# mLSTM and stick-breaking mixers, MLP and three-branch attention on 512 tokens

A Trainium2 kernel in Tile, and a series of changes to it. Each change is traced through the code, then its result is given.

The kernel runs one token block of 512 rows through a first mixer, an MLP and a three-branch attention block; most projections use float32r operands split into a rounded part and a remainder. `Weights` streams packed weight blocks from HBM through three raw and four split slots, and the matmuls write eight PSUM banks handed out in turn by `ring`. In the attention block the loop over pairs `p`, branches, heads and row blocks emits scores, flips and mixes, while `Filler` weaves projections and queued jobs between those steps. The vector and scalar engines evacuate PSUM, and together with GPSIMD they normalize and gate the results. Semaphores and slot reuse are derived from the order in which the code emits reads and writes, so the emission order of fill work decides which tile gets a slot first.

## The inputs

The reference program's inputs, by name, type and shape:

~~~text
x: float32 [1, 512, 1024]
norm_mix_g: float32 [1, 1024]
w_in: float32 [1, 1024, 8208]
b_if: float32 [1, 16]
b_gate: float32 [1, 2048]
conv_w: float32 [1, 4, 1024]
mlstm_norm_g: float32 [1, 1024]
sb_q_norm_g: float32 [1, 128]
sb_k_norm_g: float32 [1, 128]
w_out: float32 [1, 1024, 1024]
norm_mlp_g: float32 [1, 1024]
w_up: float32 [1, 1024, 4096]
w_down: float32 [1, 4096, 1024]
pre_norm_gain_2: float32 [1, 1024]
post_norm_gain_2: float32 [1, 1024]
rel_bias_table_2: float32 [32, 16]
nsa_w_in_2: float32 [1, 1024, 5680]
nsa_w_out_2: float32 [1, 1024, 1024]
nsa_cmp_k_pos_2: float32 [1, 32, 64]
nsa_cmp_k_w1_2: float32 [1, 2048, 256]
nsa_cmp_k_w2_2: float32 [1, 256, 64]
nsa_cmp_v_pos_2: float32 [1, 32, 64]
nsa_cmp_v_w1_2: float32 [1, 2048, 256]
nsa_cmp_v_w2_2: float32 [1, 256, 64]
ret_w_in_2: float32 [0, 1024, 6144]
ret_w_out_2: float32 [0, 2048, 1024]
ret_gn_gain_2: float32 [0, 2048]
~~~

## The kernel

This version passes the check below. Parts that the changes do not touch are left out, as marked.

~~~python
from contextlib import ExitStack
import numpy as np
import concourse.bass as bass
import concourse.tile as tile
from concourse import mybir
from concourse._compat import with_exitstack
F32 = mybir.dt.float32
F32R = mybir.dt.float32r
AF = mybir.ActivationFunctionType
OP = mybir.AluOpType
AX = mybir.AxisListType
PSUM = bass.MemoryType.PSUM
T = 512
D = 1024
KT = 8
EPS = 1e-6
NEG = -1e30
LOOKAHEAD = 3
FILL = 2100.0
LAG = 2
TAIL = 2
ZB = 5
MLAG = 2
COOL = 4
WARM = 12
SH = 2
FH = 2
POOL_FROM = 142
QB = 16
ENTER = 6
DLY = 3
NUMS = 3
LATE = 2
P_GMIX, P_GMLP, P_GPRE, P_GML, P_BGA, P_BGB = 0, 8, 16, 24, 32, 40
P_CONV, P_SBQ, P_SBK, P_BIF, P_POSK, P_POSV = 48, 80, 81, 82, 83, 115
NPRM = 147
C_ID, C_OH, C_OHC, C_MASKC, C_MASKR, C_VALID = 0, 128, 512, 1024, 1040, 1424
NCST = 1425
WIDTH = {"u": 544, "h": 512, "v": 560}
# ... lines 40 to 47 left out
    def pair(j):
        return [("p", "w_in", q_b + 256 * j, k_b + 256 * j, k) for k in range(4)]
    def gates(m):
        return [("t", "w_in", c + 128 * m) for c in (o_a, g_a, g_b)]
# ... lines 52 to 66 left out
    def keys(g):
        return [("k", "nsa_w_in", k_s + 64 * g, k_w + 64 * g)]
    def queries(half):
        return [("t", "nsa_w_in", 512 * half + 128 * m) for m in range(4)]
    def zs(p):
        return [("t", "nsa_w_in", z0 + 1024 * b + 128 * p) for b in ((1, 2, 0) if p % 2 == 0 and p else (0, 1, 2))]
# ... lines 73 to 114 left out
    def bucket(dist):
        n = np.maximum(dist, 0)
        nf = np.maximum(n, 1).astype(np.float32)
        large = 16 + (np.log(nf / np.float32(16)) / np.float32(np.log(8.0)) * np.float32(16)).astype(np.int32)
        return np.where(n < 16, n, np.minimum(large, 31))
# ... lines 120 to 131 left out
class Weights:
    def __init__(self, nc, pool, src):
        self.nc, self.pool, self.src = nc, pool, src
        self.width = [WIDTH.get(e[0], 1024) for e in weight_plan()]
        self.n = src.shape[0]
        self.loaded = 0
        self.used = 0
        self.ready = []
    def _load(self):
        nc = self.nc
        n = self.width[self.loaded]
        raw = self.pool.tile([128, 1024], F32, name="wr", tag="wr", bufs=3)[:, 0:n]
        nc.sync.dma_start(raw, self.src[self.loaded][:, 0:n])
        hi = self.pool.tile([128, 1024], F32R, name="wh", tag="wh", bufs=4)[:, 0:n]
        lo = self.pool.tile([128, 1024], F32R, name="wl", tag="wl", bufs=4)[:, 0:n]
# ... lines 147 to 151 left out
    def ahead(self, n=LOOKAHEAD):
        while self.loaded < min(self.used + n, self.n):
            self._load()
    def next(self, ahead=LOOKAHEAD + 1):
        self.ahead(ahead)
        self.used += 1
        return self.ready.pop(0)
class Filler:
    def __init__(self):
        self.work = []
        self.debt = 0.0
        self.left = 0.0
        self.jobs = []
        self.blocked = False
        self.ticks = 0
    def add(self, gen, cost):
        self.work.append(gen)
        self.left += cost
        return gen
    def _step(self):
        try:
            ns = next(self.work[0])
        except StopIteration:
            self.work.pop(0)
            return True
        self.blocked = ns is None
        if ns is None:
            return False
        self.debt -= ns
        self.left -= ns
        return True
    def soon(self, ready, job):
        self.jobs.append((ready, job))
    def _job(self, force=False):
        for i, (ready, job) in enumerate(self.jobs):
            if ready():
                self.jobs.pop(i)
                ns = job()
                self.debt -= ns
                return True
        return False
    def run(self, ns):
# ... lines 194 to 199 left out
        if not self.work:
            self.debt = 0.0
    def finish(self, gen=None):
        while self.work and (gen is None or gen in self.work):
            if not self._step():
                self.ticks += 4
                assert self._job()
        while gen is None and self.jobs:
            self.ticks += 2
            assert self._job()
        self.debt = min(self.debt, 0.0)
def emit(gen):
    for _ in gen:
        pass
@with_exitstack
def tile_blocks(ctx, tc, x, xt, wts, prm, cst, table, post_g, w2k, w2v, out):
    nc = tc.nc
    v, s, g, pe, sy = nc.vector, nc.scalar, nc.gpsimd, nc.tensor, nc.sync
    glob = ctx.enter_context(tc.tile_pool(name="glob", bufs=1))
    dram = ctx.enter_context(tc.tile_pool(name="dram", bufs=1, space=bass.MemoryType.DRAM))
    W = Weights(nc, glob, wts)
    banks = ctx.enter_context(tc.tile_pool(name="banks", bufs=1, space=PSUM))
    def ring(*ids):
        turn = [0]
        def take():
            i = ids[turn[0] % len(ids)]
            turn[0] += 1
            return banks.tile([128, T], F32, name=f"b{i}", tag=f"b{i}", bufs=1)
        return take
    pr = glob.tile([128, NPRM], F32, name="pr")
    sy.dma_start(pr, prm)
    ident = glob.tile([128, 128], F32, name="ident")
    ones = glob.tile([128, 128], F32, name="ones")
    v.memset(ones, 1.0)
    warm = glob.tile([128, 128], F32, name="warm", tag="dg", bufs=2)
# ... lines 235 to 238 left out
    mhalf = glob.tile([128, 32], F32, name="mhalf")
    v.memset(mhalf, -0.5)
    def col(base, k, rows=128):
        return pr[0:rows, base + k:base + k + 1]
    def small(shape, name, bufs=2):
        return glob.tile(shape, F32, name=name, tag=name, bufs=bufs)
    def ts(out_, in_, s1, s2=None, op0=OP.mult, op1=None, eng=None):
        if s2 is None:
            (eng or v).tensor_scalar(out_, in_, s1, None, op0)
        else:
            (eng or v).tensor_scalar(out_, in_, s1, s2, op0, op1)
    def stt(out_, a, sc, b, op0, op1):
        v.scalar_tensor_tensor(out_, a, sc, b, op0, op1)
    def tt(out_, a, b, op=OP.mult, eng=None):
        (eng or v).tensor_tensor(out_, a, b, op)
    def hi_lo(hi, lo, src, hi_in=None, scale=None):
        if scale is None:
            s.copy(hi, src)
            tt(lo, src, hi.bitcast(F32), OP.subtract)
        else:
            s.activation(hi, src, AF.Identity, scale=scale)
            stt(lo, src, scale, hi.bitcast(F32), OP.mult, OP.subtract)
    def rsqrt_mean(ssq, n, name, cols):
        m = small([128, cols], name + "m")
        ts(m, ssq, 1.0 / n, EPS, OP.mult, OP.add)
        r = small([128, cols], name + "r")
        tt(r, m, mhalf[:, 0:cols], OP.pow, eng=g)
        return r
    def row_broadcast(psum, r, name, scale=None):
        ps = psum()
        for tb in range(4):
            dg = glob.tile([128, 128], F32, name="dg", tag="dg", bufs=2)
            ts(dg, ident, r[:, tb:tb + 1])
            pe.matmul(ps[:, 128 * tb:128 * tb + 128], ones, dg, start=True, stop=True)
        o = glob.tile([128, T], F32, name=name, tag="rb", bufs=1)
        s.copy(o, ps)
        return o
    def act_tiles(kt):
        h = glob.tile([128, T], F32R, name=f"ah{kt}", tag="ah", bufs=8)
        l = glob.tile([128, T], F32R, name=f"al{kt}", tag="al", bufs=8)
        return h, l
    def gen_t(psum, acts, evac, w=None, m=128):
        wh, wl = w if w is not None else W.next()
        ps = psum()
# ... lines 283 to 293 left out
        yield 650.0
    def proj_t(psum, acts, w=None, m=128):
        got = []
        emit(gen_t(psum, acts, got.append, w, m))
        return got[0]
    def gen_n(psum, acts, evac, tail=1, w=512):
        n = len(acts) // 2
        ps = [psum() for _ in range(4)]
        held = []
        for k2 in range(n):
            wh, wl = W.next()
            if k2 < n - tail:
                order = [(k2, wh, wl, k, tb) for k in range(2) for tb in range(4)]
            else:
                held.append((k2, wh, wl))
                if k2 < n - 1:
                    continue
                order = [(*w, k, tb) for tb in range(4) for w in held for k in range(2)]
            for kk, wh, wl, k, tb in order:
                ah, al = acts[2 * kk + k]
                tsl = slice(128 * tb, 128 * tb + 128)
                a = wh[:, w * k:w * k + w]
                b = wl[:, w * k:w * k + w]
                o = ps[tb][:, 0:w]
                end = kk == n - 1 and k == 1
                pe.matmul(o, ah[:, tsl], a, start=(kk == 0 and k == 0), stop=False)
                pe.matmul(o, ah[:, tsl], b, start=False, stop=False)
                W.last = pe.matmul(o, al[:, tsl], a, start=False, stop=end)
                if end:
                    evac(tb, ps[tb])
                yield 650.0
    def proj_n(psum, acts, tail=1):
        got = {}
        emit(gen_n(psum, acts, got.__setitem__, tail))
        return [got[tb] for tb in range(4)]
# ... lines 329 to 338 left out
    def first_mixer():
        with tc.tile_pool(name="pa", bufs=1) as pa:
            pj, sc, mx, tp, av = ring(0, 1, 2, 3), ring(4), ring(5), ring(6), ring(7)
            acts = []
            for kt in range(KT):
                xk = pa.tile([128, T], F32, name="xk", tag="w2", bufs=2)
# ... lines 345 to 353 left out
            xn = glob.tile([128, 4, D], F32, name="xn", tag="xbig")
# ... lines 355 to 358 left out
            ha = glob.tile([128, 8, T], F32, name="ha", tag="xbig")
            with tc.tile_pool(name="pm", bufs=1) as pm:
                VA = pm.tile([128, 4, 8, 130], F32, name="VA")
                v.memset(VA[:, :, :, 128:129], 1.0)
                gt = pm.tile([128, 4, 40], F32, name="gt")
                v.memset(gt, 0.0)
                def values(h0, n, w):
                    def evac(tb, ps):
                        s.activation(VA[:, tb, h0:h0 + n, 0:128],
                                     ps[:, 0:128 * n].rearrange("p (a b) -> p a b", a=n), AF.Identity,
                                     scale=rs[:, tb:tb + 1])
                        if w > 128 * n:
                            s.activation(gt[:, tb, :].rearrange("p (a b) -> p a b", b=8)[:, 0:5:4, :],
                                         ps[:, 128 * n:128 * n + 16].rearrange("p (a b) -> p a b", a=2),
                                         AF.Identity, scale=rs[:, tb:tb + 1])
                    emit(gen_n(pj, acts, evac, w=w))
# ... lines 375 to 380 left out
                gi = pa.tile([40, T], F32, name="gi", tag="w2", bufs=2)
                ts(gi, ps[0:40, :], col(P_BIF, 0, 40), op0=OP.add)
                with tc.issue_after(first.ins):
                    R = row_broadcast(mx, rs, "rbc")
                fa = pa.tile([8, T], F32, name="fa", tag="w2", bufs=2)
                stt(fa, gi[32:40, :], -1.0, gi[32:40, :], OP.mult, OP.max)
                s.activation(fa, fa, AF.Exp, scale=-1.0)
                s.activation(fa, fa, AF.Ln, bias=1.0)
                lf = pa.tile([8, T], F32, name="lf", tag="w2b", bufs=2)
                ts(lf, gi[32:40, :], 0.0, op0=OP.min)
                tt(lf, lf, fa, OP.subtract)
                F = pa.tile([8, T], F32, name="F", tag="w2b", bufs=2)
                v.tensor_tensor_scan(F, lf, lf, 0.0, OP.add, OP.bypass)
                um = pa.tile([40, T], F32, name="um", tag="ke", bufs=2)
                v.memset(um, 0.0)
                tt(um[0:8, :], gi[0:8, :], F, OP.subtract)
                M = pa.tile([8, T], F32, name="M", tag="w2b", bufs=2)
                v.tensor_tensor_scan(M, um[0:8, :], um[0:8, :], 0.0, OP.max, OP.bypass)
                stt(um[32:40, :], F, -1.0, M, OP.mult, OP.subtract)
                mst = pa.tile([40, T], F32R, name="mst", tag="be", bufs=2)
                v.tensor_copy(mst, um)
                v.tensor_copy(mst[0:8, :], M)
                tt(mst[32:40, :], M, mst[0:8, :].bitcast(F32), OP.subtract)
                s8 = pa.tile([40, 8], F32R, name="s8")
                tt(s8, ident[0:40, 0:8], ident[0:40, 32:40], OP.add)
                values(6, 2, 256)
                pst = sc()
                for tb in range(4):
                    pe.transpose(pst[:, 40 * tb:40 * tb + 40], um[:, 128 * tb:128 * tb + 128], ident[0:40, 0:40])
                un = pa.tile([128, 4, 40], F32, name="un")
                v.tensor_copy(un, pst[:, 0:160].rearrange("p (a b) -> p a b", a=4))
                enm = pa.tile([128, 4, 8], F32, name="enm")
                s.activation(enm, un[:, :, 32:40], AF.Exp)
                late = []
                spare = pa.tile([128, 4096], F32, name="spare", tag="VB", bufs=1)
                pj3, sc2 = ring(0, 1, 2), ring(4, 3)
                def flip_head(h, num):
                    pst = tp()
                    for tb in range(4):
                        pe.transpose(pst[:, 128 * tb:128 * tb + 128], num[:, tb, 0:128], ident)
                    s.activation(ha[:, h, :], pst, AF.Identity, scale=col(P_GML, h))
                for j in range(4):
                    qk = []
                    for i in range(2):
                        ps = proj_t(pj3, acts)
                        xp = pm.tile([128, T + 4], F32, name="xp", tag="xp", bufs=2)
                        v.memset(xp[:, 0:3], 0.0)
                        tt(xp[:, 3:T + 3], ps, R)
                        y = pm.tile([128, T], F32, name="y", tag="cv", bufs=2)
                        cb = P_CONV + 4 * (4 * i + j)
                        s.activation(y, xp[:, 0:T], AF.Identity, scale=pr[:, cb:cb + 1])
                        for t in range(1, 4):
                            stt(y, xp[:, t:t + T], pr[:, cb + t:cb + t + 1], y, OP.mult, OP.add)
                        th = xp[:, 0:T]
                        s.activation(th, y, AF.Tanh, scale=0.5)
                        stt(y, th, 1.0, y, OP.add, OP.mult)
                        qk.append(y)
                    q_, k_ = qk
                    for e in range(2):
                        h = 2 * j + e
                        rows = slice(64 * e, 64 * e + 64)
                        other = slice(64 - 64 * e, 128 - 64 * e)
                        if e == 0:
                            qs, kh, kl = (pm.tile([128, T], F32R, name="st", tag=f"st{i}", bufs=1) for i in range(3))
                        else:
                            st = pa.tile([128, 4, T], F32R, name="AT", tag="AT", bufs=1)
                            qs, kh, kl = (st[:, i, :] for i in range(3))
                        s.copy(qs[rows, :], q_[rows, :])
                        tt(qs[other, :], q_[rows, :], qs[rows, :].bitcast(F32), OP.subtract)
                        s.copy(kh[rows, :], k_[rows, :])
                        s.copy(kh[other, :], k_[rows, :])
                        tt(kl[rows, :], k_[rows, :], kh[rows, :].bitcast(F32), OP.subtract)
                        mb = mx()
                        pe.matmul(mb, s8[:, h:h + 1].to_broadcast([40, 128]), mst, start=True, stop=True)
                        PT = []
                        for sb in range(4):
                            n = T - 128 * sb
                            E = pm.tile([128, n], F32, name="E", tag=f"E{sb}", bufs=2)
                            s.activation(E, mb[:, 128 * sb:T], AF.Exp, scale=-1.0, bias=un[:, sb, h:h + 1])
                            g.affine_select(E[:, 0:128], E[:, 0:128], pattern=[[1, 128]], compare_op=OP.is_ge,
                                            fill=0.0, base=0, channel_multiplier=-1)
                            S = sc2()
                            ks = slice(128 * sb, 128 * sb + 128)
                            pe.matmul(S[:, 0:n], kh[:, ks], qs[:, 128 * sb:T], start=True, stop=False)
                            last = pe.matmul(S[:, 0:n], kl[rows, ks], qs[rows, 128 * sb:T], start=False, stop=True)
                            stt(E, S[:, 0:n], 0.125 / 4, E, OP.mult, OP.mult)
                            PT.append(E)
                        if len(late) > LATE:
                            with tc.issue_after(last.ins):
                                flip_head(*late.pop(0))
                        num = spare[:, 516 * (h % NUMS):516 * (h % NUMS) + 516].rearrange("p (a b) -> p a b", a=4)
                        sq = small([128, 4], "sq")
                        for half in range(2):
                            o = av()
                            o2 = o[:, 0:258].rearrange("p (a b) -> p a b", a=2)
                            for i in range(2):
# ... lines 477 to 481 left out
                        jk = glob.tile([128, 128], F32, name="jk", tag="dg", bufs=2)
# ... lines 483 to 498 left out
            with tc.tile_pool(name="py", bufs=1) as py:
                VB = pa.tile([128, 4, D], F32, name="VB", tag="VB", bufs=1)
                def load_values():
                    for c in range(2):
                        ps = proj_n(pj, acts)
                        for tb in range(4):
                            s.activation(VB[:, tb, 512 * c:512 * c + 512], ps[tb], AF.Identity,
                                         scale=rs[:, tb:tb + 1])
# ... lines 507 to 513 left out
                def pair(j):
                    ps = proj_n(pj, acts)
                    Q = pa.tile([128, 4, T], F32, name="Q", tag="Q", bufs=1)
                    ss = small([128, 4, 4], "ssp")
                    for tb in range(4):
                        s.activation(Q[:, tb, :], ps[tb], AF.Identity, scale=rs[:, tb:tb + 1])
                        q2 = pa.tile([128, T], F32, name="q2", tag="w2", bufs=2)
# ... lines 521 to 530 left out
                def pair_heads(j, Q):
                    for e in range(2):
                        QK = []
                        for i, gain in ((0, gqs), (1, col(P_SBK, 0))):
# ... lines 535 to 538 left out
                            hl = [pa.tile([128, T], F32R, name="qkt", tag=f"qkt{i}{a}", bufs=1) for a in range(2)]
# ... lines 540 to 542 left out
                def heads(h, qt, kt_):
                    AT = pa.tile([128, 4, T], F32, name="AT", tag="AT", bufs=1)
                    for tb in range(4):
# ... lines 546 to 550 left out
                        be = pa.tile([128, T], F32, name="be", tag="be", bufs=2)
                        ke = pa.tile([128, T], F32, name="ke", tag="ke", bufs=2)
# ... lines 553 to 558 left out
                        inc = pa.tile([128, T + 1], F32, name="inc", tag="inc", bufs=2)
# ... lines 560 to 572 left out
                    ob[h] = pa.tile([128, T], F32, name="ob", tag="ob", bufs=3)
                    s.copy(ob[h], o)
                ys = [None] * 8
                def gates(m):
                    t3 = []
                    for i in range(3):
                        ps = proj_t(pj, acts)
                        o = py.tile([128, T], F32, name="gt", tag=f"gt{i}", bufs=1)
# ... lines 581 to 591 left out
                    yh = py.tile([128, T], F32R, name="yh", tag="yh", bufs=8)
                    yl = py.tile([128, T], F32R, name="yl", tag="yl", bufs=8)
                    hi_lo(yh, yl, so)
                    ys[m] = (yh, yl)
                Q = pair(0)
                load_values()
                pair_heads(0, Q)
                Q = pair(1)
                gates(0)
                pair_heads(1, Q)
                for j in (2, 3):
                    Q = pair(j)
# ... lines 604 to 608 left out
                xbig = glob.tile([128, 4, D], F32, name="xbig", tag="xbig")
# ... lines 610 to 616 left out
    bt_d = dram.tile([16, 128, 384], F32, name="bt_d")
    x2_d = dram.tile([128, 4, D], F32, name="x2_d")
    cb_d = dram.tile([128, 4, 16, 32], F32, name="cb_d")
    def bias_loads(pb):
        tb_ = pb.tile([32, 16], F32, name="tb_")
        sy.dma_start(tb_, table)
        t31 = pb.tile([32, 16], F32, name="t31")
        sy.dma_start(t31, table[31:32, :].to_broadcast([32, 16]))
        oh = pb.tile([32, 384], F32, name="oh")
        sy.dma_start(oh, cst[0:32, C_OH:C_OH + 384])
        mr = pb.tile([16, 384], F32, name="mr")
        sy.dma_start(mr, cst[0:16, C_MASKR:C_MASKR + 384])
        ohc = pb.tile([128, 512], F32, name="ohc")
        sy.dma_start(ohc, cst[:, C_OHC:C_OHC + 512])
        mc = pb.tile([128, 16], F32, name="mc")
        sy.dma_start(mc, cst[:, C_MASKC:C_MASKC + 16])
        tt(tb_, t31, tb_, OP.subtract)
        bd = pb.tile([128, 4, 16], F32, name="bd")
# ... lines 635 to 638 left out
    def bias_tables(psum, pb, tb_, oh, mr, ohc, mc, bd):
        ps = psum()
        pe.matmul(ps[0:16, 0:384], tb_, oh, start=True, stop=True)
        tr = pb.tile([16, 384], F32, name="tr")
# ... lines 643 to 647 left out
        near = pb.tile([128, 16, 16], F32, name="near")
        tt(near, ps[:, 0:256].rearrange("p (k h) -> p h k", h=16),
           mc[:, None, :].to_broadcast([128, 16, 16]), OP.add)
        cb = pb.tile([128, 4, 16, 32], F32, name="cb")
# ... lines 652 to 661 left out
    def mlp(x1):
        with tc.tile_pool(name="ml", bufs=1) as ml, tc.tile_pool(name="pb", bufs=1) as pb:
# ... lines 664 to 668 left out
            for tb in range(4):
                jk = glob.tile([128, D], F32, name="jk2", tag="wr", bufs=3)
# ... lines 671 to 674 left out
            for f in range(2):
                hid = []
                for m in range(16):
# ... lines 678 to 680 left out
                    a = ml.tile([128, T], F32, name="a", tag="ra", bufs=2)
                    s.activation(a, ps, AF.Relu)
                    a2 = ml.tile([128, T], F32, name="a2", tag="ra2", bufs=2)
                    s.activation(a2, a, AF.Square)
                    h = ml.tile([128, T], F32R, name="hh", tag="hh", bufs=18)
                    l = ml.tile([128, T], F32R, name="hl", tag="hl", bufs=18)
                    hi_lo(h, l, a2)
                    hid.append((h, l))
                for c in range(2):
                    ps = proj_n(pj, hid, 1 + 3 * f * c)
                    for tb in range(4):
                        xs = x1[:, tb, 512 * c:512 * c + 512]
                        stt(xs, ps[tb], r2[:, tb:tb + 1], xs, OP.mult, OP.add)
                        if f == 1:
                            sy.dma_start(x2_d[:, tb, 512 * c:512 * c + 512], xs)
                            jk = glob.tile([128, T], F32, name="jk4", tag="rb", bufs=1)
                            s.activation(jk, xs, AF.Square, accum_out=ssq2[:, c, tb:tb + 1])
        return ssq2
    def nsa(x2, ssq2):
        pn = ctx.enter_context(tc.tile_pool(name="pn", bufs=1))
        valid = glob.tile([128, 1], F32, name="valid")
        sy.dma_start(valid, cst[:, C_VALID:C_VALID + 1])
        kst, qst = {}, {}
        with ExitStack() as pts:
            pt = pts.enter_context(tc.tile_pool(name="pt", bufs=1))
            bank, sc, tp, av = ring(0, 1, 7), ring(2, 3), ring(4, 5), ring(6)
            opened, when, used = [0], [0], [0]
            def pj():
                opened[0] += 1
                when[0] = fill.ticks
                return bank()
            mx = bank
            acts = [act_tiles(kt) for kt in range(KT)]
            def enter(hf):
                tbs = slice(2 * hf, 2 * hf + 2)
                q = small([128, 2], "q2")
                tt(q, ssq2[:, 0, tbs], ssq2[:, 1, tbs], OP.add)
                r = rsqrt_mean(q, D, "rs", 2)
# ... lines 719 to 733 left out
            def half_step(ps, w, hf, kt):
                cs = slice(256 * hf, 256 * hf + 256)
                ah, al = acts[kt]
                a = w[0][:, 128 * kt:128 * kt + 128]
                b = w[1][:, 128 * kt:128 * kt + 128]
                for i, (l_, r_) in enumerate(((a, ah), (a, al), (b, ah))):
                    pe.matmul(ps[:, cs], l_, r_[:, cs], start=(kt + i == 0),
                              stop=(kt == KT - 1 and i == 2), skip_group_check=True)
            vcb = pn.tile([128, 4, 2, 128], F32, name="vcb")
            kc = pn.tile([128, 4, 2, 32], F32R, name="kc")
            gn = pn.tile([128, 4, 48], F32, name="gn")
            vst = pn.tile([128, 4, 8, 128], F32R, name="vst")
            den = pn.tile([128, 4, 16], F32, name="den")
            ptall = glob.tile([128, 2, 2, 4, 256], F32R, name="ptall", tag="xbig")
            turn = [0]
            fill = Filler()
            def tmp(name="w"):
                return pt.tile([128, T], F32, name=name, tag="w", bufs=2)
            def keys_evac(gq):
                def evac(ps):
                    ks = tmp("ks")
                    s.copy(ks, ps)
                    for br in range(2):
                        kh = pn.tile([128, T], F32R, name="kh", tag="kh", bufs=4)
                        kl = pn.tile([128, T], F32R, name="kl", tag="kl", bufs=4)
                        src = ks[64 * br:64 * br + 64, :]
                        same = slice(64 * br, 64 * br + 64)
                        for d_ in range(2):
# ... lines 762 to 766 left out
            def keys(gq):
                return gen_t(pj, acts, keys_evac(gq))
            def queries_evac(m):
                def evac(ps):
                    for e in range(2):
                        q = pn.tile([128, T], F32R, name="q", tag="qy", bufs=QB)
# ... lines 773 to 778 left out
            def queries(m):
                return gen_t(pj, acts, queries_evac(m))
            def values(br):
                def evac(tb, ps):
                    src = ps[:, 0:256].rearrange("p (g d) -> p g d", g=4)
                    hi = vst[:, tb, 4 * br:4 * br + 4, 0:64]
                    gs = gn[:, tb, 24 * br:24 * br + 24]
                    s.activation(gs, ps[:, 256:280], AF.Tanh, scale=0.5)
                    ts(gs, gs, 0.25, 0.25, OP.mult, OP.add)
                    s.copy(hi, src)
                    tt(vst[:, tb, 4 * br:4 * br + 4, 64:128], src, hi.bitcast(F32), OP.subtract)
                emit(gen_n((ring(3, 4, 5, 6), ring(2, 0, 1, 7))[br], acts, evac, w=280))
                if br == 0:
                    ts(gn[:, 0, 0:16], gn[:, 0, 0:16], valid)
            def compress(i, hooks=((), ())):
                src = []
                def evac(ps):
                    t_ = tmp("kv")
                    s.copy(t_, ps)
                    src.append(t_)
                for m in range(2):
                    yield from weave(gen_t(pj, acts, evac), hooks[m])
                w2 = pt.tile([128, 2, 128 if i == 0 else 64], F32, name="w2", tag="pct", bufs=1)
                sy.dma_start(w2, (w2k if i == 0 else w2v).rearrange("p (a b) -> p a b", a=2))
                base = (P_POSK, P_POSV)[i]
                Fs = []
                def block(j1, j2):
                    F_ = pt.tile([128, 4, 4, 32], F32, name="F_", tag="z", bufs=ZB)
                    tc.keep_in_program_order(g.memset(F_[:, :, :, 31:32], 0.0))
                    for gq in range(4):
                        r0 = 64 * (gq % 2)
                        kvv = src[gq // 2][r0:r0 + 64, :].rearrange("p (c j b) -> p b j c", j=8, b=2)
                        for jj in range(2):
                            p0 = base + 16 * jj + 8 * j1 + 4 * j2
                            tt(F_[64 * jj:64 * jj + 64, :, gq, 0:31],
                               kvv[:, jj, 4 * j2:4 * j2 + 4, j1:j1 + 31],
                               pr[r0:r0 + 64, p0:p0 + 4, None].to_broadcast([64, 4, 31]), OP.add)
                    Fh = pn.tile([128, 4, 128], F32R, name="Fh", tag="qy", bufs=QB)
                    Fl = pn.tile([128, 4, 128], F32R, name="Fl", tag="qy", bufs=QB)
                    src_ = F_.rearrange("p j g c -> p j (g c)")
                    s.copy(Fh, src_)
                    tt(Fl, src_, Fh.bitcast(F32), OP.subtract, eng=g)
                    Fs.append((Fh, Fl))
                for k, ns in enumerate(project(0, i)):
                    if k % 2 == 0:
                        block(k // 4, k // 2 % 2)
                    yield ns
                return Fs, w2
            def cmp_hidden(Fs, st):
# ... lines 828 to 840 left out
                th = pt.tile([128, 256], F32, name="th", tag="z", bufs=ZB)
# ... lines 842 to 845 left out
            def cmp_middle(th):
                pst = mx()
                for k in range(2):
                    pe.transpose(pst[:, 128 * k:128 * k + 128], th[:, 128 * k:128 * k + 128], ident)
                hT = pt.tile([128, 256], F32, name="hT", tag="z", bufs=ZB)
                ts(hT, pst[:, 0:256], 0.5)
                return hT
            pct = {}
            def cmp_output(i, hT, w2):
# ... lines 855 to 864 left out
                else:
                    vc = glob.tile([128, 128], F32, name="vc", tag="dg", bufs=2)[:, 0:64]
# ... lines 867 to 869 left out
            def spread_values(gq):
                vc = pct["v"]
                for r in range(4):
                    o = vcb[32 * r:32 * r + 32, gq, r // 2, 64 * (r % 2):64 * (r % 2) + 64]
                    (s.copy, v.tensor_copy)[r % 2](o, vc[32 * gq:32 * gq + 32, :])
            def project(p, br):
                if (p, br) in zt:
                    return
                while live[0] == ZB:
                    yield None
                live[0] += 1
                z = pt.tile([128, T], F32, name="z", tag="z", bufs=ZB)
                def evac(ps):
                    s.activation(z, ps, AF.Tanh, scale=0.5)
                    stt(z, z, 1.0, ps, OP.add, OP.mult)
                yield from gen_t(pj, acts, evac)
                zt[p, br] = z
            zt = {}
            live = [0]
            def weave(gen, hooks):
                for k, ns in enumerate(gen):
                    yield ns
                    if k in hooks:
                        hooks[k]()
            def early():
                st = {}
                def middle():
                    st["hT"] = cmp_middle(st["th"])
                def output(i):
                    cmp_output(i, st["hT"], st[i])
                Fs, st[0] = yield from compress(0)
                yield from both(cmp_hidden(Fs, st), queries(4))
                Fs, st[1] = yield from compress(1, ({2: middle}, {2: lambda: output(0)}))
                yield from both(cmp_hidden(Fs, st), queries(5))
                yield from weave(project(0, 2), {3: middle})
                attend(0)
                yield from weave(keys(2), {1: lambda: output(1), 3: lambda: spread_values(0), 5: lambda: spread_values(1)})
            def both(a, b):
                for k, ns in enumerate(b):
                    yield ns
                    if k % 2 == 1:
                        try:
                            yield next(a)
                        except StopIteration:
                            pass
                yield from a
            sums = {}
            def load_near(gq):
                P = glob.tile([128, 16, 32], F32, name="Pc", tag="rb", bufs=1)
                sy.dma_start(P.rearrange("p (t r) c -> p t r c", t=4), cb_d[:, :, 4 * gq:4 * gq + 4, :])
                pct["p", gq] = P
            def cmp_scores(gq, half):
                P = pct["p", gq]
                S = mx()
# ... lines 924 to 933 left out
            def cmp_shift(gq):
                P = pct["p", gq]
                mns = small([128, 16], "mns")
                v.tensor_reduce(mns, P, AX.X, OP.min)
                tt(P, P, mns[:, :, None].to_broadcast([128, 16, 32]), OP.subtract)
            def cmp_exp(gq):
                P = pct["p", gq]
                s.activation(P, P, AF.Exp, scale=-1.0)
                v.reduce_sum(den[:, :, 4 * gq:4 * gq + 4], P.rearrange("p (t r) c -> p t r c", t=4), AX.X)
            def cmp_gate(gq):
                P = pct["p", gq]
# ... lines 945 to 949 left out
            def cmp_flip(gq):
                P = pct["p", gq]
# ... lines 952 to 955 left out
                o = pt.tile([128, T], F32, name="pct", tag="pct", bufs=1)
# ... lines 957 to 960 left out
            def finish(p):
                used[0] = opened[0]
                rb = mx()
                pe.matmul(rb, vcb[:, p // 2, p % 2, :], pct[p], start=True, stop=True)
                z = zt[p, 0]
                tt(z, z, rb)
                merge(p, z)
                return 860.0
            def merge(p, z):
# ... lines 970 to 974 left out
                if len(part) == 3:
                    t0 = fill.ticks
                    fill.soon(lambda: fill.ticks >= t0 + DLY, lambda: split(p, part[0]))
            latest = [None]
            def split(p, y):
                yh = pn.tile([128, T], F32R, name="yh", tag="qy", bufs=QB)
                yl = pn.tile([128, T], F32R, name="yl", tag="qy", bufs=QB)
                with tc.issue_after(latest[0].ins):
                    hi_lo(yh, yl, y)
                ys[p] = (yh, yl)
                live[0] -= 1
                return 0.0
            def free():
                return opened[0] > used[0] and fill.ticks >= when[0] + COOL or fill.blocked or not fill.work
            def attend(p):
                for br in (1, 2):
                    if p in done and (p, br) in zt and (p, br) not in joined:
                        joined.add((p, br))
                        z = zt[p, br]
                        tt(z, z, done[p][br - 1], eng=g)
                        merge(p, z)
            joined = set()
            def attended(p, ots):
                done[p] = ots
                attend(p)
            def combine(p):
                def flip(gq):
                    used[0] = opened[0]
                    cmp_flip(gq)
                    pct[2 * gq] = pct[2 * gq + 1] = pct.pop(("t", gq))
                    fill.soon(free, lambda: finish(2 * gq))
                    if gq < 3:
                        load_near(gq + 1)
                def score(gq, half):
                    return {SH: lambda: cmp_scores(gq, half)}
                def shift(gq):
                    return {0: lambda: cmp_shift(gq), 2: lambda: cmp_exp(gq), 4: lambda: cmp_gate(gq)}
# ... lines 1012 to 1017 left out
                elif p == 3:
                    order = ((0, shift(1)), (1, {FH: lambda: flip(1)}), (2, {}))
                elif p % 2:
                    order = ((0, {FH: lambda: flip(gq)}), (1, {}), (2, {}))
                else:
                    order = ((1, score(gq, 0)), (2, score(gq, 1)), (0, shift(gq)))
                for br, hooks in order:
                    yield from weave(project(p, br), hooks)
                    attend(p)
                    if br == 0 and p % 2:
                        fill.soon(lambda: free() and p in pct, lambda: finish(p))
            class Unit:
                def __init__(self, h, br, bt, t1):
                    self.h, self.br, self.bt, self.t1 = h, br, bt, t1
                    self.P = {}
                    self.PT = {}
                def scores(self, tb):
                    h, br = self.h, self.br
                    kh, kl = kst[h // 4, br]
                    n = 128 * tb + 128
                    S = sc()
                    q = qst[h][:, 128 * tb:128 * tb + 128]
                    pe.matmul(S[:, 0:n], q, kh[:, 0:n], start=True, stop=False)
                    pe.matmul(S[:, 0:n], q, kl[:, 0:n], start=False, stop=True)
                    nm = small([128, 1], "nm", 4)
                    v.tensor_tensor_reduce(S[:, 0:n], S[:, 0:n], self.bt[:, h % 2, 512 - n:512], 1.0,
                                           -NEG, OP.add, OP.min, nm)
                    P = pt.tile([128, n], F32, name="P", tag=f"P{tb}", bufs=1)
                    rd = small([128, 1], "rd", 4)
                    latest[0] = s.activation(P[:, 0:n], S[:, 0:n], AF.Exp, bias=nm, scale=-1.0, accum_out=rd)
                    v.reciprocal(rd, rd)
                    ts(P[:, 0:n], P[:, 0:n], rd, gn[:, tb, 16 * br + 16 + h:16 * br + 17 + h], OP.mult, OP.mult)
                    self.P[tb] = P
                def flip(self, tb):
                    n = 128 * tb + 128
                    half, i = divmod(tb, 2)
                    if i == 0:
                        self.PT[half] = (ptall[:, turn[0], 0], ptall[:, turn[0], 1])
                        turn[0] = 1 - turn[0]
                    PTh, PTl = self.PT[half]
                    P = self.P.pop(tb)
                    pst = tp()
                    for sb in range(tb + 1):
                        pe.transpose(pst[:, 128 * sb:128 * sb + 128], P[:, 128 * sb:128 * sb + 128], ident)
                    src = pst[:, 0:n].rearrange("p (a b) -> p a b", b=128)
                    hi = PTh[:, 0:tb + 1, 128 * i:128 * i + 128]
                    s.copy(hi, src)
                    tt(PTl[:, 0:tb + 1, 128 * i:128 * i + 128], src, hi.bitcast(F32), OP.subtract)
# ... lines 1066 to 1083 left out
            def attention(fill):
# ... lines 1085 to 1095 left out
                def mixes(limit=MLAG):
                    if len(pend_mix) > 0 and (tick[0] >= pend_mix[0][2] + limit):
                        u, half, _ = pend_mix.pop(0)
                        u.mix(half)
                        if u.h % 2 == 1 and u.br == 1 and half == 1:
                            attended(u.h // 2, u.ots)
                def flips(limit):
                    if len(pend_flip) > limit:
                        u, tb = pend_flip.pop(0)
                        u.flip(tb)
                        if tb % 2 == 1:
                            return [(u, tb // 2, tick[0])]
                    return []
                bts = []
                bt2 = [pt.tile([128, 2, 512], F32, name="bt", tag=f"bt{i}", bufs=1) for i in range(2)]
                for bt in bt2:
                    v.memset(bt[:, :, 0:256], 0.0)
                def load_bias(p):
                    bt = bt2[p % 2]
                    base = bt_d[2 * p:2 * p + 2]
                    sy.dma_start(bt[:, :, 256:512], bass.AP(tensor=base.tensor, offset=base.offset + 127,
                                                            ap=[[383, 128], [128 * 384, 2], [1, 256]]))
                    bts.append(bt)
                load_bias(0)
                for p in range(8):
                    while p >= 2 and not {(p - 2, 1), (p - 2, 2)} <= joined:
                        fill.ticks += 1
                        assert fill._job() or fill._step() or fill.ticks < 9999
                    while (p // 2, 1) not in kst or 2 * p + 1 not in qst:
                        assert fill._step()
                    bt = bts.pop(0)
                    ots = []
                    for br in range(2):
                        t1 = pt.tile([128, T], F32, name="t1", tag="ot", bufs=4)
                        ots.append(t1)
                        for e in range(2):
                            u = Unit(2 * p + e, br, bt, t1)
                            u.ots = ots
                            for tb in range(4):
                                steps -= 1
                                tick[0] += 1
                                ns = FILL if p < 2 else fill.left / (steps + TAIL)
                                u.scores(tb)
                                fill.run(ns / 2)
                                new = flips(LAG)
                                fill.run(ns / 2)
                                mixes()
                                pend_mix += new
                                pend_flip.append((u, tb))
                            if br == 0 and e == 1 and p < 7:
                                load_bias(p + 1)
                while pend_flip or pend_mix:
                    tick[0] += 1
                    new = flips(0)
                    fill.run(ns)
                    mixes()
                    pend_mix += new
# ... lines 1153 to 1174 left out
        with tc.tile_pool(name="pf", bufs=1) as pf:
            pj = ring(*range(8))
            gb_ = pf.tile([128, D], F32, name="gb_")
            sy.dma_start(gb_, post_g.to_broadcast([128, D]))
            ssq = pf.tile([128, 2, 4], F32, name="ssq2")
            yg = pf.tile([128, 4, D], F32, name="yg")
            means = []
            xr = glob.tile([128, 4, D], F32, name="xr", tag="xbig")
            sy.dma_start(xr, x2_d)
            for c in range(2):
                ps = proj_n(pj, ys, 1 + 2 * c)
                for tb in range(4):
                    cs = slice(512 * c, 512 * c + 512)
                    jk = glob.tile([128, T], F32, name="jk3", tag="wr", bufs=3)
                    s.activation(jk, ps[tb], AF.Square, accum_out=ssq[:, c, tb:tb + 1])
                    m = pf.tile([128, 1], F32, name="m", tag=f"m{c}{tb}")
# ... lines 1191 to 1208 left out
ARGS = ["x", "xt", "wts", "prm", "cst", "table", "post_g", "w2k", "w2v"]
def host_arrays(x, norm_mix_g, w_in, b_if, b_gate, conv_w, mlstm_norm_g, sb_q_norm_g, sb_k_norm_g, w_out,
# ... lines 1211 to 1213 left out
    A = lambda a: np.asarray(a)
# ... lines 1215 to 1220 left out
    def cols(a, k):
        return A(a).reshape(k, 128).T
# ... lines 1223 to 1242 left out
def kernel(**inputs):
# ... lines 1244 to 1247 left out
    aps = [nc.dram_tensor(f"in_{n}_dram", arrays[n].shape, mybir.dt.from_np(arrays[n].dtype),
                          kind="ExternalInput").ap() for n in ARGS]
    out = nc.dram_tensor("out_0_dram", (T, D), F32, kind="ExternalOutput").ap()
# ... lines 1251 to 1255 left out
~~~

## The check

Each version is built for the chip and then run in the instruction-level simulator with its race detector on. The run must end, and the outputs must be finite and agree with the reference within bounds. A version can fail by a data race (a PSUM bank conflict among them), a semaphore race, a deadlock, NaN or inf, wrong values, a read of memory that it has not written, or a refusal by the build. The simulator fills memory that was never written with NaN and refuses most reads of bytes that still belong to an earlier tile. Tile gives a tile its slot at its first write; tiles of one tag take their slots in the order in which the code first writes them, while other ready work may be reordered; a deadlock over slots is found when the kernel is built.

## Change 1, to the kernel above

~~~diff
--- before.py
+++ after.py
@@ -397,12 +397,13 @@
                 M = pa.tile([8, T], F32, name="M", tag="w2b", bufs=2)
                 v.tensor_tensor_scan(M, um[0:8, :], um[0:8, :], 0.0, OP.max, OP.bypass)
                 stt(um[32:40, :], F, -1.0, M, OP.mult, OP.subtract)
-                mst = pa.tile([40, T], F32R, name="mst", tag="be", bufs=2)
-                v.tensor_copy(mst, um)
+                mst = pa.tile([128, T], F32R, name="mst", tag="be", bufs=2)
+                v.memset(mst.bitcast(F32), 0.0)
+                v.tensor_copy(mst[0:40, :], um)
                 v.tensor_copy(mst[0:8, :], M)
                 tt(mst[32:40, :], M, mst[0:8, :].bitcast(F32), OP.subtract)
-                s8 = pa.tile([40, 8], F32R, name="s8")
-                tt(s8, ident[0:40, 0:8], ident[0:40, 32:40], OP.add)
+                s8 = pa.tile([128, 8], F32R, name="s8")
+                tt(s8, ident[:, 0:8], ident[:, 32:40], OP.add)
                 values(6, 2, 256)
                 pst = sc()
                 for tb in range(4):
@@ -419,6 +420,10 @@
                     for tb in range(4):
                         pe.transpose(pst[:, 128 * tb:128 * tb + 128], num[:, tb, 0:128], ident)
                     s.activation(ha[:, h, :], pst, AF.Identity, scale=col(P_GML, h))
+                st = pa.tile([128, 4, T], F32R, name="AT", tag="AT", bufs=1)
+                kz = [pm.tile([128, T], F32R, name="kz"), st[:, 2, :]]
+                for e in range(2):
+                    v.memset(kz[e][64 - 64 * e:128 - 64 * e, :].bitcast(F32), 0.0)
                 for j in range(4):
                     qk = []
                     for i in range(2):
@@ -441,17 +446,17 @@
                         rows = slice(64 * e, 64 * e + 64)
                         other = slice(64 - 64 * e, 128 - 64 * e)
                         if e == 0:
-                            qs, kh, kl = (pm.tile([128, T], F32R, name="st", tag=f"st{i}", bufs=1) for i in range(3))
+                            qs, kh = (pm.tile([128, T], F32R, name="st", tag=f"st{i}", bufs=1) for i in range(2))
                         else:
-                            st = pa.tile([128, 4, T], F32R, name="AT", tag="AT", bufs=1)
-                            qs, kh, kl = (st[:, i, :] for i in range(3))
+                            qs, kh = (st[:, i, :] for i in range(2))
+                        kl = kz[e]
                         s.copy(qs[rows, :], q_[rows, :])
                         tt(qs[other, :], q_[rows, :], qs[rows, :].bitcast(F32), OP.subtract)
                         s.copy(kh[rows, :], k_[rows, :])
                         s.copy(kh[other, :], k_[rows, :])
                         tt(kl[rows, :], k_[rows, :], kh[rows, :].bitcast(F32), OP.subtract)
                         mb = mx()
-                        pe.matmul(mb, s8[:, h:h + 1].to_broadcast([40, 128]), mst, start=True, stop=True)
+                        pe.matmul(mb, s8[:, h:h + 1].to_broadcast([128, 128]), mst, start=True, stop=True)
                         PT = []
                         for sb in range(4):
                             n = T - 128 * sb
@@ -462,7 +467,7 @@
                             S = sc2()
                             ks = slice(128 * sb, 128 * sb + 128)
                             pe.matmul(S[:, 0:n], kh[:, ks], qs[:, 128 * sb:T], start=True, stop=False)
-                            last = pe.matmul(S[:, 0:n], kl[rows, ks], qs[rows, 128 * sb:T], start=False, stop=True)
+                            last = pe.matmul(S[:, 0:n], kl[:, ks], qs[:, 128 * sb:T], start=False, stop=True)
                             stt(E, S[:, 0:n], 0.125 / 4, E, OP.mult, OP.mult)
                             PT.append(E)
                         if len(late) > LATE:
~~~

The change widens `mst`, `s8` and the `kl` operand to 128 partitions, zero-fills the added rows, and allocates `st` and `kz` once ahead of the `j` loop. Two things are to be checked: whether every added row that the full-height matmuls read holds a zero in at least one operand and a finite value in the other, and whether the zeroed halves of `kz` stay untouched through all heads.

`v.memset(mst.bitcast(F32), 0.0)` covers 128 partitions before the copies fill rows 0 to 39, so rows 40 to 127 hold zero. Columns 0:8 and 32:40 of the identity `ident` have their ones in rows 0 to 7 and 32 to 39, so `s8` is zero in the added rows too. For `kl`, the `other` half is 64:128 at `e == 0` and 0:64 at `e == 1`, exactly what `kz[e][64 - 64 * e:128 - 64 * e, :]` zeroes. Facing it, `qs[other, :]` holds the remainder of `q_`, written before the matmul. Every added product is zero.

`kz[0]` is a tile of its own and `kz[1]` is `st[:, 2, :]`, while `qs` and `kh` at `e == 1` are `st[:, 0, :]` and `st[:, 1, :]`. The only write to `kl` in the loop is `tt(kl[rows, :], ...)`, the opposite half, so the zeros survive all eight heads. Tracked dependencies put each rewrite behind the earlier head's matmuls. In `pm`, `kz` takes the 2,048 bytes that the third `st` tile gives up.

Verdict: it passes the check.

Result: the version passed the check.

## Change 2, to the kernel above

~~~diff
--- before.py
+++ after.py
@@ -462,7 +462,7 @@
                             S = sc2()
                             ks = slice(128 * sb, 128 * sb + 128)
                             pe.matmul(S[:, 0:n], kh[:, ks], qs[:, 128 * sb:T], start=True, stop=False)
-                            last = pe.matmul(S[:, 0:n], kl[rows, ks], qs[rows, 128 * sb:T], start=False, stop=True)
+                            last = pe.matmul(S[:, 0:n], kl[:, ks], qs[:, 128 * sb:T], start=False, stop=True)
                             stt(E, S[:, 0:n], 0.125 / 4, E, OP.mult, OP.mult)
                             PT.append(E)
                         if len(late) > LATE:
~~~

The change makes the second score matmul of each block contract over all 128 partitions of `kl` and `qs` instead of `rows` alone. Two things are to be checked: whether every partition of `kl` in the `other` half has been written before this matmul reads it, and whether the products from that half add nothing to `S`.

At `h` = 0, `e == 0`, `kl` is the third tile from `(pm.tile([128, T], F32R, name="st", tag=f"st{i}", bufs=1) for i in range(3))`. Its one write is `tt(kl[rows, :], k_[rows, :], kh[rows, :].bitcast(F32), OP.subtract)`, with `rows` 0:64. `qs` and `kh` each get a second write into `other`; `kl` gets none. Partitions 64 to 127 are therefore unwritten when the second matmul of `sb` = 0 takes `kl[:, ks]` as its stationary operand. Half of that 128 by 128 operand has no value, and the simulator refuses the read there.

The moving operand's other half, `qs[other, :]`, is the remainder of `q_` after rounding, which is not zero in general. With `start=False` those 64 products are added to `S`, and no zero stands on either side to cancel them. Whatever those partitions hold would be multiplied by that remainder and added to the scores, so the refusal points at a real fault.

At `e == 1`, `st[:, 2, :]` has the same hole in 0:64; head 0 meets its own first.

Verdict: it reads memory that it has not written, or goes out of bounds.

Result: the version read memory that it had not written, or went out of bounds.

~~~text
RuntimeError: Attempt to read data for sbuf tensor st_705 (id: 115) accessed memory that's partially uninitialized
~~~

## Change 3, to the kernel above

~~~diff
--- before.py
+++ after.py
@@ -745,6 +745,13 @@
             vst = pn.tile([128, 4, 8, 128], F32R, name="vst")
             den = pn.tile([128, 4, 16], F32, name="den")
             ptall = glob.tile([128, 2, 2, 4, 256], F32R, name="ptall", tag="xbig")
+            gz = pn.tile([128, 152], F32R, name="gz")
+            v.memset(gz.bitcast(F32), 0.0)
+            gsel = pn.tile([128, 2, 128], F32R, name="gsel")
+            for b in range(2):
+                tt(gsel[:, b, :].rearrange("p (e d) -> p e d", e=2),
+                   ident[:, 2 * b:2 * b + 2, None].to_broadcast([128, 2, 64]),
+                   ident[:, 4 + 2 * b:6 + 2 * b, None].to_broadcast([128, 2, 64]), OP.add)
             turn = [0]
             fill = Filler()
             def tmp(name="w"):
@@ -904,6 +911,7 @@
                 yield from weave(project(0, 2), {3: middle})
                 attend(0)
                 yield from weave(keys(2), {1: lambda: output(1), 3: lambda: spread_values(0), 5: lambda: spread_values(1)})
+                started[0] = True
             def both(a, b):
                 for k, ns in enumerate(b):
                     yield ns
@@ -986,9 +994,43 @@
                 return 0.0
             def free():
                 return opened[0] > used[0] and fill.ticks >= when[0] + COOL or fill.blocked or not fill.work
+            def gate_rows(p, dn):
+                gs = small([128, 4, 2, 2], "gs")
+                v.reciprocal(gs, dn)
+                tt(gs, gs, gn[:, :, 16:48].rearrange("p t (b h) -> p t b h", b=2)[:, :, :, 2 * p:2 * p + 2])
+                g4 = gs.rearrange("p t b e -> p t (b e)")
+                gh = gz[:, 0:32].rearrange("p (t c) -> p t c", c=8)
+                v.tensor_copy(gh[:, :, 0:4], g4)
+                tt(gh[:, :, 4:8], g4, gh[:, :, 0:4].bitcast(F32), OP.subtract)
+                t0 = fill.ticks
+                fill.soon(lambda: fill.ticks >= t0 + 2, lambda: gate_flip(p))
+                return 0.0
+            def gate_flip(p):
+                pst = tp()
+                for tb in range(4):
+                    pe.transpose(pst[:, 128 * tb:128 * tb + 128], gz[:, 8 * tb:8 * tb + 128].bitcast(F32), ident)
+                o = pt.tile([128, T], F32R, name="gT", tag="w", bufs=2)
+                s.copy(o, pst)
+                t0 = fill.ticks
+                for br in (1, 2):
+                    fill.soon(lambda br=br: fill.ticks >= t0 + 2 and (p, br) in zt, lambda br=br: gate_scale(p, br, o))
+                return 450.0
+            def gate_scale(p, br, o):
+                rb = tp()
+                pe.matmul(rb, gsel[:, br - 1, :], o, start=True, stop=True)
+                z = zt[p, br]
+                tt(z, z, rb)
+                scaled.add((p, br))
+                if {(p, 1), (p, 2)} <= scaled:
+                    gated.add(p)
+                attend(p)
+                return 230.0
+            scaled = set()
+            gated = {-1}
+            started = [False]
             def attend(p):
                 for br in (1, 2):
-                    if p in done and (p, br) in zt and (p, br) not in joined:
+                    if p in done and (p, br) in scaled and (p, br) not in joined:
                         joined.add((p, br))
                         z = zt[p, br]
                         tt(z, z, done[p][br - 1], eng=g)
@@ -1027,8 +1069,8 @@
                     if br == 0 and p % 2:
                         fill.soon(lambda: free() and p in pct, lambda: finish(p))
             class Unit:
-                def __init__(self, h, br, bt, t1):
-                    self.h, self.br, self.bt, self.t1 = h, br, bt, t1
+                def __init__(self, h, br, bt, t1, dn):
+                    self.h, self.br, self.bt, self.t1, self.dn = h, br, bt, t1, dn
                     self.P = {}
                     self.PT = {}
                 def scores(self, tb):
@@ -1043,10 +1085,8 @@
                     v.tensor_tensor_reduce(S[:, 0:n], S[:, 0:n], self.bt[:, h % 2, 512 - n:512], 1.0,
                                            -NEG, OP.add, OP.min, nm)
                     P = pt.tile([128, n], F32, name="P", tag=f"P{tb}", bufs=1)
-                    rd = small([128, 1], "rd", 4)
-                    latest[0] = s.activation(P[:, 0:n], S[:, 0:n], AF.Exp, bias=nm, scale=-1.0, accum_out=rd)
-                    v.reciprocal(rd, rd)
-                    ts(P[:, 0:n], P[:, 0:n], rd, gn[:, tb, 16 * br + 16 + h:16 * br + 17 + h], OP.mult, OP.mult)
+                    latest[0] = s.activation(P[:, 0:n], S[:, 0:n], AF.Exp, bias=nm, scale=-1.0,
+                                             accum_out=self.dn[:, tb, br, h % 2:h % 2 + 1])
                     self.P[tb] = P
                 def flip(self, tb):
                     n = 128 * tb + 128
@@ -1125,11 +1165,12 @@
                         assert fill._step()
                     bt = bts.pop(0)
                     ots = []
+                    dn = small([128, 4, 2, 2], "dn")
                     for br in range(2):
                         t1 = pt.tile([128, T], F32, name="t1", tag="ot", bufs=4)
                         ots.append(t1)
                         for e in range(2):
-                            u = Unit(2 * p + e, br, bt, t1)
+                            u = Unit(2 * p + e, br, bt, t1, dn)
                             u.ots = ots
                             for tb in range(4):
                                 steps -= 1
@@ -1144,6 +1185,7 @@
                                 pend_flip.append((u, tb))
                             if br == 0 and e == 1 and p < 7:
                                 load_bias(p + 1)
+                    fill.soon(lambda p=p, dn=dn: p - 1 in gated and started[0], lambda p=p, dn=dn: gate_rows(p, dn))
                 while pend_flip or pend_mix:
                     tick[0] += 1
                     new = flips(0)
~~~

The change leaves `P` unnormalized, collects row sums in `dn`, and applies reciprocal and gate to `z` through the queued jobs `gate_rows`, `gate_flip` and `gate_scale`. Two things are to be checked: whether each `gT` tile and the other tiles of tag `w` always find one of its two slots, and whether `gate_rows` rewrites `gz` and `dn` slots recycle only after the earlier pair's reads are issued.

Tag `w` has two slots, used in the printed code by `ks`, by the two `kv` tiles that `compress` keeps in `src`, and by `gT`. The job for `gate_rows` waits for `started[0]`, which `early` sets after both `compress` calls and `keys(2)`, so no `gT` falls among the `kv` tiles. Afterwards `p - 1 in gated` admits one pair at a time, and a pair enters `gated` only when both `gate_scale` calls, the readers of its `o`, are emitted. One `gT` holds one slot; `ks`, local to its `evac`, uses the other. The `zt` entries that `gate_scale` awaits come from `project`, whose `z` has tag `z`, not `w`. The slots suffice.

`gate_rows(p + 1)` needs `p` in `gated`, hence follows the transposes of `gate_flip(p)` in the code, and the tracked dependency holds its writes to `gz` behind those reads. All 16 sums of a `dn` are emitted before its job is queued. Pair `p + 2` reuses a `dn` slot only after `(p, 1)` and `(p, 2)` are in `joined`, so the reciprocal of `gate_rows(p)` is already emitted.

Verdict: it passes the check.

Result: the version passed the check.
